# A change to a kernel

A Trainium2 kernel in raw Bass. Each change is traced through the code before it is run; then its result is given, and at the end why.

## The inputs

From the reference program:

~~~python
D_MODEL = 1024
BATCH = 1
SEQ = 512
DEPTH = 2
GRID_W = 64
CTX_LEN = 256
Q_BLOCK = 128
ROPE_BASE = 10000.0
EPS = 1e-6
NEG_INF = -1e30
MLA_HEADS = 8
MLA_Q_RANK = 256
MLA_KV_RANK = 128
MLA_NOPE = 64
MLA_ROPE = 32
MLA_V = 64
SWA_HEADS = 8
SWA_KV_HEADS = 2
SWA_DIM = 64
SWA_WINDOW = 128
NA_HEADS = 8
NA_DIM = 64
NA_KH = 8
NA_KW = 16
GQA_HEADS = 4
GQA_KV_HEADS = 2
GQA_DIM = 128
D_FF = 2816
CONV_W = 3
EVEN_MLA_IN = MLA_Q_RANK + MLA_KV_RANK + MLA_ROPE
EVEN_SWA_IN = (SWA_HEADS + 2 * SWA_KV_HEADS) * SWA_DIM
EVEN_IN = EVEN_MLA_IN + EVEN_SWA_IN
EVEN_MIX = MLA_HEADS * MLA_V + SWA_HEADS * SWA_DIM
ODD_NA_IN = 3 * NA_HEADS * NA_DIM
ODD_GQA_IN = (GQA_HEADS + 2 * GQA_KV_HEADS) * GQA_DIM
ODD_IN = ODD_NA_IN + ODD_GQA_IN
ODD_MIX = NA_HEADS * NA_DIM + GQA_HEADS * GQA_DIM
kernel_name = 'hybrid_mla_swa_natten_gqa_convffn_prefix'
~~~

The reference program's inputs, by name, type and shape:

~~~text
x: float32 [1, 512, 1024]
c: float32 [1, 1024]
ctx: float32 [1, 256, 1024]
c_ctx: float32 [1024]
ada_w: float32 [2, 1024, 6144]
ada_b: float32 [2, 6144]
pre_mix_g: float32 [2, 1024]
post_mix_g: float32 [2, 1024]
pre_ffn_g: float32 [2, 1024]
post_ffn_g: float32 [2, 1024]
ffn_up: float32 [2, 1024, 5632]
ffn_conv_w: float32 [2, 3, 2816]
ffn_conv_b: float32 [2, 2816]
ffn_down: float32 [2, 2816, 1024]
even_w_in: float32 [1, 1024, 1184]
even_w_out: float32 [1, 1024, 1024]
mla_q_norm_g: float32 [1, 256]
mla_w_uq: float32 [1, 256, 768]
mla_kv_norm_g: float32 [1, 128]
mla_w_ukv: float32 [1, 128, 1024]
swa_sink: float32 [1, 8]
odd_w_in: float32 [1, 1024, 2560]
odd_w_out: float32 [1, 1024, 1024]
na_rpb: float32 [1, 8, 15, 31]
gqa_q_g: float32 [1, 128]
gqa_k_g: float32 [1, 128]
~~~

## The kernel

This version passes the check below. Parts that the changes do not touch are left out, as marked.

~~~python
import math
from contextlib import ExitStack
import concourse.bass as bass
import numpy as np
from concourse import mybir
P = 128
D = 1024
LAT, CTX = 512, 256
ROWS = LAT + CTX
LT, NT = LAT // P, ROWS // P
KC = D // P
GRID_W = 64
EPS = 1e-6
NEG = -1e30
Q_RANK, KV_RANK, ROPE_D, NOPE = 256, 128, 32, 64
MLA_IN = Q_RANK + KV_RANK + ROPE_D
MLA_D = NOPE + ROPE_D
EVEN_IN, ODD_IN = 1184, 2560
FF = 2816
FT = FF // P
# ... lines 21 to 24 left out
WIDE = 512
WIDES = 2 * D // WIDE
TZ_W = 2 * GRID_W - 1
NA_ROWS = 14
class Chain:
    def __init__(self, eng, sem):
        self.eng, self.sem, self.n, self.term = eng, sem, 0, 0
    def inc(self, instruction):
        instruction.then_inc(self.sem, 1)
        self.n += 1
    def wait(self):
        self.eng.wait_ge(self.sem, self.term + self.n)
def run_loop(eng, first, last, body, chain=None, growth=0):
    if last <= first:
        return
    if last == first + 1:
        body(first)
        return
    with eng.Fori(first, last) as i:
        if chain is not None:
            start = chain.n
            chain.term = (i - first) * growth if growth else 0
        body(i)
        if chain is not None:
            assert chain.n - start == growth, (chain.n - start, growth)
            chain.term, chain.n = 0, start + growth * (last - first)
# ... lines 51 to 79 left out
    def unit(self, t):
        if self.name in ("mla", "gqa"):
            return (t, (0, 3), (3, 3)) if t < LT else (t, (4, 1), (5, 1))
        if self.name == "na":
            return t, (0, LT), (LT, NT - LT)
        if t >= LT:
            return t, (LT, 0), (LT, NT - LT)
        lo = max(t - 1, 0)
        return t, (lo, min(t + 2, LT) - lo), (LT, NT - LT)
# ... lines 89 to 95 left out
def build(nc, I, C, out):
    fp32, f32r = mybir.dt.float32, mybir.dt.float32r
    ALU, ACT, AX = mybir.AluOpType, mybir.ActivationFunctionType, mybir.AxisListType
    ds = bass.ds
# ... lines 100 to 104 left out
    xs = [scratch(f"x_after_{n}", [ROWS, D]) for n in ("mix0", "ffn0", "mix1")]
# ... lines 106 to 108 left out
    with ctx:
        def sb(name, shape, dt=fp32):
            return ctx.enter_context(nc.sbuf_tensor(name, shape, dt))
        def sem(name):
            return ctx.enter_context(nc.semaphore(name))
        G_EL, Y_EL = FT * ROWS, NT * D
# ... lines 115 to 117 left out
        act_hi, act_lo = sb("act_hi", [P, KC, ROWS], f32r), sb("act_lo", [P, KC, ROWS], f32r)
        w_raw = sb("w_raw", [P, 2, 2048])
        w_hi, w_lo = sb("w_hi", [P, 2, 2048], f32r), sb("w_lo", [P, 2, 2048], f32r)
# ... lines 121 to 130 left out
        sinks, nsinks = sb("sinks", [P, 8]), sb("nsinks", [P, 8])
        ada_bias, ada_row = sb("ada_bias", [2, 2, ADA_COLS]), sb("ada_row", [2, 2, ADA_COLS])
# ... lines 133 to 139 stand in the diff
        rsum, rinv = sb("rsum", [P, 2, 2]), sb("rinv", [P, 2, 2])
        G = arena[:, 0:G_EL].rearrange("p (t r) -> p t r", t=FT)
        Y = arena[:, G_EL:G_EL + Y_EL].rearrange("p (t d) -> p t d", t=NT)
# ... lines 143 to 145 left out
        def kilo(n):
            return arena[:, n * D:(n + 1) * D]
# ... lines 148 to 154 stand in the diff
        wide_raw += [nc.alloc_sbuf_tensor_at(f"wide_raw{n}", [P, KC, WIDE], fp32, offset=act_at + n * 4 * KC * ROWS)
                     for n in range(2)]
        sel = sb("sel", [2, 2, P])
        at = [arena_at]
# ... lines 159 to 166 left out
        at[0] = at_end
# ... lines 168 to 201 left out
        def bank(b, n=512, off=0):
            return ps[:, b * 512 + off:b * 512 + off + n]
        c_in, const_in = sem("c_in"), sem("const_in")
# ... lines 205 to 210 stand in the diff
        mm_done = sem("mm_done")
        acc_evac = sem("acc_evac")
        t_done, t_hi, t_free = sem("t_done"), sem("t_hi"), sem("t_free")
        wide_in = [[sem(f"wide_in{n}{h}") for h in range(2)] for n in range(WIDES)]
        wide_bias, ident_in = sem("wide_bias"), sem("ident_in")
        spread, shift_out = sem("spread"), sem("shift_out")
# ... lines 217 to 223 stand in the diff
        stage_out = [sem(f"stage_out{i}") for i in range(4)]
# ... lines 225 to 235 left out
        g_hi, g_lo = sem("g_hi"), sem("g_lo")
# ... lines 237 to 251 left out
        ROWT = [NT, LT]
# ... lines 253 to 289 left out
        BASE, total = {}, dict.fromkeys("t th mm w ev st s tt pv hd y h xl xs mod gain nm nsq f g".split(), 0)
# ... lines 291 to 295 left out
        def base(name, what):
            return BASE[name][what]
        PV0 = OL0 = 1
        ADA_IN0 = list(range(8)) + list(range(14, 22))
        def ada_round(layer, g):
            if layer == 0:
                return base("in0", "t") + ADA_IN0[g - ADA_FIRST]
            return base("up0", "t") + g
        def at_least(eng, sem, value):
            if not (isinstance(value, int) and value <= 0):
                eng.wait_ge(sem, value)
# ... lines 307 to 309 left out
        def wait_apart(eng, *waits):
            for s, v in waits:
                eng.wait_ge(s, v)
                eng.sem_inc(passed, 1)
        NORMS = {
            "norm0": (None, (0, 1), (0, 0), None, ("pre_mix_g", 0), None, None),
            "norm1": ((0, 2), (0, 4), (0, 3), ("post_mix_g", 0), ("pre_ffn_g", 0), None, 0),
            "norm2": ((0, 5), (1, 1), (1, 0), ("post_ffn_g", 0), ("pre_mix_g", 1), 0, 1),
            "norm3": ((1, 2), (1, 4), (1, 3), ("post_mix_g", 1), ("pre_ffn_g", 1), 1, 2),
# ... lines 319 to 324 stand in the diff
            if k is None:
                return I["x"][0, t * P:(t + 1) * P, :] if t < LT else I["ctx"][0, (t - LT) * P:(t - LT + 1) * P, :]
# ... lines 327 to 330 left out
        def _(sp):
            def raw_free(u):
                at_least(sp, w_lo_done, u - 1)
            def k_unit(u, w, k0, kn, c0, cn):
# ... lines 335 to 337 left out
                if kn == 1:
                    for a, b in ((0, cn // 2), (cn // 2, cn)):
                        sp.dma_start(dst[:, 0, a:b], v[:, k0, c0 + a:c0 + b]).then_inc(w_in[u % 2], 16)
                else:
                    for a, b in ((0, kn // 2), (kn // 2, kn)):
                        sp.dma_start(dst[:, a:b, :], v[:, k0 + a:k0 + b, c0:c0 + cn]).then_inc(w_in[u % 2], 16)
            def up_unit(layer, t, slot):
                v = I["ffn_up"][layer].rearrange("(k p) c -> p k c", p=P)
# ... lines 346 to 355 stand in the diff
                b = I["ada_b"][layer:layer + 1, ds(g * ADA_COLS, ADA_COLS)]
                sp.dma_start(ada_bias[:, slot], b.to_broadcast([2, ADA_COLS])).then_inc(ada_in[slot], 16)
            def mod_loads(name):
# ... lines 359 to 362 left out
                for m, lc in enumerate((gate, scale, shift)):
                    if lc is None:
                        continue
                    for v in range(NORM_STREAMS[name]):
                        src = mods[lc[0], v:v + 1, lc[1] * D:(lc[1] + 1) * D]
                        sp.dma_start(mod_row[m][v], src.to_broadcast([P, D])).then_inc(mod_in, 16)
            def gain_loads(name):
                post, pre = NORMS[name][3:5]
                for n, g in enumerate((post, pre)):
                    if g is not None:
                        src = I[g[0]][g[1]:g[1] + 1, :]
# ... lines 374 to 486 left out
            for layer in range(2):
# ... lines 488 to 525 left out
                for half in range(2):
                    w0 = w_down + half * (FT // 2)
                    def down_trip(i):
                        for k in range(2):
                            wait_apart(sp, (w_lo_done, i * 2 + (w0 + k - 1)))
                            down_unit(layer, i * 4 + 2 * k, half, (w0 + k) % 2)
                    down_trip(0)
                    if layer == half == 0:
                        for k in range(2):
                            sp.wait_ge(t_free, ada_round(1, FT - 2 + k) + 1)
# ... lines 536 to 544 stand in the diff
                    w_in1 = base("in1", "w")
# ... lines 546 to 548 left out
                        k_unit(w_in1 + n, *units[n])
                sp.wait_ge(g_lo, base(f"down{layer}", "g") + FT)
                gain_loads(nf)
                x_moves(nf, range(2))
                if layer == 0:
                    k_unit(w_in1 + 2, *units[2])
                x_moves(nf, range(2, NORM_TILES[nf] + 2))
                if layer == 0:
                    for n in range(3, len(units) - 2):
                        k_unit(w_in1 + n, *units[n])
        @block.tensor
        def _(pe):
            mm = nc.tensor.matmul
# ... lines 562 to 590 left out
            def ada_across(r, slot, count):
                ring_free(r)
                pe.wait_ge(ada_summed, count)
                o = bank(6 + slot, ADA_COLS)[0:2, :]
                for v in range(2):
                    last = mm(o, stream[:, v, :], ada_sum[:, v, :], start=v == 0, stop=v == 1)
                last.then_inc(t_done, 1)
            def turn(r, rb, srcs, pn=P):
                if pn < P and not (isinstance(r, int) and r <= 1):
                    wait_apart(pe, (t_free, r - 1))
                else:
                    ring_free(r)
                for n, src in enumerate(srcs):
                    last = nc.tensor.transpose(bank(6 + rb % 2)[0:pn, n * P:(n + 1) * P], src, ident[:, :])
# ... lines 605 to 625 stand in the diff
            def unit_mm(slot, tiles, kn, n, lhs, k0, start, stop, wk0=0, after=None):
                wh = w_hi[:, slot, :]
                wl = w_lo[:, slot, :]
                for b, t in enumerate(tiles):
# ... lines 630 to 633 left out
                    for k in range(kn):
                        rows = slice(t * P, (t + 1) * P)
                        cols = slice((wk0 + k) * n, (wk0 + k + 1) * n)
# ... lines 637 to 641 left out
            def first_tile(layer, b):
                name = f"in{layer}"
                u = base(name, "w")
                _, cn, tiles = IN_CHUNKS[layer][0]
                if b == 0:
                    weights(u)
                if b in tiles:
                    unit_mm(u % 2, [b], 4, cn, (act_hi, act_lo), 0, True, False)
# ... lines 650 to 697 left out
            def attention(name, a):
# ... lines 699 to 792 left out
                for k in range(-1, last_step + 1):
# ... lines 794 to 807 left out
                    for i in range(len(a.preps)):
                        if a.prep_at[i] == u and p + 1 < a.pairs:
                            if i == 0:
                                prep_in(p + 1)
# ... lines 812 to 829 stand in the diff
                pe.wait_ge(t_free, base(name, "t"))
                pe.wait_ge(acc_evac, base(name, "ev"))
# ... lines 832 to 854 left out
                run_loop(pe, 1, FT // 2, lambda i: [tile(i, k, True) for k in range(2)])
            def feed_down(layer):
# ... lines 857 to 864 stand in the diff
                        pe.wait_ge(w_lo_done, i * 2 + (U0 + n + 1))
                        pe.wait_ge(g_lo, i * 2 + (G0 + n + 1))
                        s = n % 2
                        unit_mm(s, tiles, 2, 512, (act_hi, act_lo), 2 * s, start, stop)
                    unit(0, -1, start=True)
# ... lines 870 to 880 stand in the diff
            pe.wait_ge(sc_ready, 1)
            mm(bank(0, 2)[0:2, :], silu[:, 0, :], silu[:, 0, :], start=True, stop=True).then_inc(pv_done, 1)
# ... lines 883 to 888 left out
            norm_turns("norm0", lambda t: first_tile(0, t))
            in_projection(0)
# ... lines 891 to 905 stand in the diff
        def _(act):
            A = nc.scalar.activation
            own = Chain(act, act_self)
            for dst, src in CVEC:
                act.dma_start(dst, src, allow_slow_non_contiguous=True).then_inc(c_in, 16)
            act.wait_ge(c_in, 16)
            A(cexp[:, :, :], cvec[:, :, :], ACT.Exp, scale=-1.0).then_inc(act_self, 1)
            own.n += 1
            for dst, src in FIRST:
                act.dma_start(dst, src, allow_slow_non_contiguous=True).then_inc(ident_in, 16)
# ... lines 916 to 942 stand in the diff
                            act.wait_ge(x_added, base(name, "y") + q + 1)
                            src = x_new[q % 2]
                        else:
# ... lines 946 to 958 stand in the diff
                    if between is not None:
                        between(n)
                    done += tiles_of[n]
                    act.wait_ge(mm_done, done)
# ... lines 963 to 1027 left out
                outputs(a.pairs - 1)
# ... lines 1029 to 1044 stand in the diff
                cols = ROWS if layer == 0 else LAT
                act.wait_ge(x_added, base(name, "y"))
                def tile(i, k, size, free):
                    wait_apart(act, (mm_done, i * 4 + (M0 + 2 * k + (2 if layer == 0 else 1))),
# ... lines 1049 to 1051 left out
                    A(c, ps[:, 3 * k * 512:3 * k * 512 + cols], ACT.Identity,
                      scale=prm[:, 0, 1:2], bias=prm[:, 0, 3:4]).then_inc(centre, 1)
# ... lines 1054 to 1067 stand in the diff
                H = FT // 2
                def g_split(chunk, s):
                    A(act_hi[:, 2 * s:2 * s + 2, 0:cols], G[:, ds(chunk, 2), 0:cols], ACT.Copy).then_inc(g_hi, 1)
                act.wait_ge(mm_done, M0)
                act.wait_ge(gated, base(name, "f"))
                for n in range(2):
                    g_split(2 * n, n)
                def step(i, k, half, c, w=1024, g=True):
# ... lines 1076 to 1082 stand in the diff
                    if g:
                        m = n + 2 - (H if n + 2 >= H and half is None else 0)
                        g_split(i * 4 + 2 * ((n + 2) % H if half is None else n + 2 - half * H), n % 2)
                run_loop(act, 0, 4, lambda i: [step(i, k, 0, 0) for k in range(2)])
                step(0, 0, 0, 8)
# ... lines 1088 to 1099 stand in the diff
                A(mod_row[2][v][:, n * WIDE:(n + 1) * WIDE], bank(b, WIDE), ACT.Copy).then_inc(shift_out, 1)
            for dst, src in CONSTS:
                act.dma_start(dst, src, allow_slow_non_contiguous=True).then_inc(const_in, 16)
# ... lines 1103 to 1107 left out
            projection_splits(sizes, 0, 0, [NT] * 6 + [2 * NT] * 2, latents)
# ... lines 1109 to 1126 stand in the diff
            V = nc.vector
            own = Chain(dve, dve_self)
            def minus_hi(out_, full, hi, sem_):
                V.tensor_sub(out_, full, hi.bitcast(fp32)).then_inc(sem_, 1)
            def split_lo(u, s, n):
                dve.wait_ge(w_hi_done, u + 1)
                minus_hi(w_lo[:, s, 0:n], w_raw[:, s, 0:n], w_hi[:, s, 0:n], w_lo_done)
# ... lines 1134 to 1138 left out
            def modulation(name):
                gate, scale = NORMS[name][:2]
                y, h = gate is not None, scale is not None
                streams = range(NORM_STREAMS[name])
                dve.wait_ge(mod_in, 16 * (base(name, "mod") + len(streams) * (y + 2 * h)))
# ... lines 1144 to 1150 stand in the diff
            def ada_multiply(slot, use):
                dve.wait_ge(ada_in[slot], use * 32)
                for k in range(KC):
                    for v in range(2):
# ... lines 1155 to 1160 left out
                        else:
                            ins = V.tensor_scalar(ada_sum[:, v, :], w, x, None, ALU.mult)
                        if k == KC - 1 and v == 1:
# ... lines 1164 to 1202 stand in the diff
                a, b = (t[:, 0:nh * 2 * w].rearrange("p (h s w) -> p h s w", h=nh, s=2) for t in tmp)
# ... lines 1204 to 1333 left out
            def attention(name, a):
# ... lines 1335 to 1390 left out
                for k in range(-1, last_step + 1):
# ... lines 1392 to 1407 left out
                    for i in range(len(a.preps)):
                        if a.prep_at[i] == u and p + 1 < a.pairs:
# ... lines 1410 to 1419 stand in the diff
                full = layer == 0
                cols = ROWS if full else LAT
                for s in range(2):
                    dve.wait_ge(x_st[s], 16 * base(name, "xs") // 2)
                if full:
                    ada_multiply(0, ADA_USES + 1)
                def tile(i, k, size, ada=full):
# ... lines 1427 to 1434 left out
                    for a, b in segments:
                        last = V.scalar_tensor_tensor(out=c[:, a:b - 1], in0=g[:, a + 1:b], scalar=prm[:, 0, 2:3],
# ... lines 1437 to 1448 left out
                run_loop(dve, 0, FT // 2 - 1, lambda i: [tile(i, k, 2048) for k in range(2)], own,
# ... lines 1450 to 1464 stand in the diff
                    n = c + k
                    if w:
                        split_lo(i * 2 + (U0 + n + 2), n % 2, w)
                    if g:
                        g_split(i * 2 + (n + 2), i * 4 + 2 * ((n + 2) % H if half is None else n + 2 - half * H),
                                n % 2)
# ... lines 1471 to 1477 left out
                step(0, 0, 9, None)
# ... lines 1479 to 1489 stand in the diff
                own.inc(V.memset(stream[:, v, v:v + 1], 1.0))
            own.wait()
            V.memset(mhalf[:, :], -0.5).then_inc(o_lo, 1)
# ... lines 1493 to 1504 left out
            def wide_scale(n):
                for v in range(2):
                    b = 2 * n + v
                    cols = slice(n * WIDE - D, (n + 1) * WIDE - D)
# ... lines 1509 to 1516 left out
            dve.wait_ge(gain_in, 16 * (base("norm0", "gain") + 1))
# ... lines 1518 to 1541 stand in the diff
            Q = nc.gpsimd
            own = Chain(pool, pool_self)
            def ada_store(layer, r, slot, g):
                pool.wait_ge(t_free, r + 1)
                pool.dma_start(mods[layer, :, ds(g * ADA_COLS, ADA_COLS)], ada_row[:, slot, :])\
                    .then_inc(ada_out[slot], 16)
            def root(dst, src, n, sem_):
                own.inc(Q.tensor_scalar(dst, src, 1.0 / n, EPS, ALU.mult, ALU.add))
                own.wait()
                ins = Q.tensor_tensor(dst, dst, mhalf[:, 0:dst.shape[1]], ALU.pow)
                if sem_ is None:
                    own.inc(ins)
                    own.wait()
                else:
                    ins.then_inc(sem_, 1)
# ... lines 1557 to 1578 stand in the diff
                def stores(tiles, n, norm_widths, dst, latent=False):
                    tiles = list(tiles)
                    def rs():
# ... lines 1582 to 1584 left out
                        at = 0
# ... lines 1586 to 1684 left out
        rows, cols = (pos // GRID_W).astype(f32), (pos % GRID_W).astype(f32)
# ... lines 1686 to 1716 left out
~~~

## The check

Each version is built for the chip and then run in the instruction-level simulator with its race detector on. The run must end, and the outputs must be finite and agree with the reference within bounds. A version can fail by a data race, a semaphore race, a deadlock, NaN or inf, wrong values, a read of memory that it has not written, or a refusal by the build. The simulator fills memory that was never written with NaN and refuses most reads of bytes that still belong to an earlier tile.

## Change 1, to the kernel above

~~~diff
--- before.py
+++ after.py
@@ -133,7 +133,7 @@
         rpb = sb("rpb", [8 * 15, P])
         flag = sb("flag", [P, 1])
         mhalf = sb("mhalf", [P, 8])
-        ssy, ssx = sb("ssy", [P, NT]), sb("ssx", [P, NT])
+        ssy, ssx = sb("ssy", [P, 2, NT]), sb("ssx", [P, NT])
         rsy, rsx = sb("rsy", [P, NT]), sb("rsx", [P, NT])
         ssh, rsh = sb("ssh", [P, 2, 4]), sb("rsh", [P, 2, 4])
         nb, nb_loc = sb("nb", [P, 2, 2]), sb("nb_loc", [P, 2, 2])
@@ -148,7 +148,7 @@
         mod_row = [[kilo(2 * m + v) for v in range(2)] for m in range(3)]
         x_in = [kilo(6), kilo(7)]
         x_new = [kilo(8), kilo(9)]
-        h_tok = [kilo(10), kilo(11)]
+        h_tok = [kilo(10), kilo(11), kilo(14)]
         wide_row = arena[0:2, 8 * D:10 * D]
         wide_raw = [arena[:, 14 * D + n * KC * WIDE:14 * D + (n + 1) * KC * WIDE].rearrange("p (k c) -> p k c", k=KC)
                     for n in range(2)]
@@ -205,6 +205,7 @@
         passed = sem("passed")
         sc_ready, ada_summed = sem("sc_ready"), sem("ada_summed")
         w_in = [sem("w_in0"), sem("w_in1")]
+        w_in_late = [sem("w_in_late0"), sem("w_in_late1")]
         w_hi_done, w_lo_done = sem("w_hi_done"), sem("w_lo_done")
         ada_in = [sem("ada_in0"), sem("ada_in1")]
         ada_out = [sem("ada_out0"), sem("ada_out1")]
@@ -217,7 +218,7 @@
         mod_in, gain_in = sem("mod_in"), sem("gain_in")
         x_ld = [sem("x_ld0"), sem("x_ld1")]
         x_st = [sem("x_st0"), sem("x_st1")]
-        sum_y, rs_y, y_scaled, x_added = sem("sum_y"), sem("rs_y"), sem("y_scaled"), sem("x_added")
+        sum_y, rs_y, x_added = sem("sum_y"), sem("rs_y"), sem("x_added")
         sum_x, rs_x, h_scaled, h_ready = sem("sum_x"), sem("rs_x"), sem("h_scaled"), sem("h_ready")
         squares, head_rs = sem("squares"), sem("head_rs")
         staged = sem("staged")
@@ -319,6 +320,23 @@
             "norm4": ((1, 5), None, None, ("post_ffn_g", 1), None, 2, "out"),
         }
         NORM_TILES = {"norm0": NT, "norm1": N0, "norm2": NT, "norm3": N1, "norm4": N1}
+        LATE = 4
+        LATE_ORDER = [18, 20, 21, 19]
+        SPLIT_PLACE = {18: 20, 19: 21, 20: 18, 21: 19}
+        def split_place(n):
+            return SPLIT_PLACE.get(n, n)
+        def late_home(n):
+            return n % 2, (1024 if n >= FT - 2 else 0), 2 * (n % 2) + (4 if n >= FT - 2 else 0)
+        def out_order(T):
+            return [(0, 0), (1, 0), (0, 1), (1, 1)] + [(t, n) for t in range(2, T) for n in range(2)]
+        def last_mm(name, t):
+            T = NORM_TILES[name]
+            if "down" in AFTER[name]:
+                return base(name, "mm") - LATE * T + LATE * (t + 1)
+            return base(name, "mm") - 2 * T + out_order(T).index((t, 1)) + 1
+        def loads_less(u):
+            return 32 * (u >= base("in1", "w"))
+        AFTER = {"norm1": "out0", "norm2": "down0", "norm3": "out1", "norm4": "down1"}
         NORM_STREAMS = {"norm0": 2, "norm1": 2, "norm2": 2, "norm3": 1, "norm4": 1}
         def x_source(name, t):
             k = NORMS[name][5]
@@ -346,10 +364,11 @@
                 for half in range(2):
                     dst = w_raw[:, slot, half * 1024:(half + 1) * 1024].rearrange("p (k c) -> p k c", k=KC)
                     sp.dma_start(dst, v[:, :, ds(up_cols(t, half), P)]).then_inc(w_in[slot], 16)
-            def down_unit(layer, k, half, slot):
+            def down_unit(layer, k, half, slot, at=0):
                 for j in range(2):
                     src = I["ffn_down"][layer][ds((k + j) * P, P), half * 512:(half + 1) * 512]
-                    sp.dma_start(w_raw[:, slot, j * 512:(j + 1) * 512], src).then_inc(w_in[slot], 16)
+                    sp.dma_start(w_raw[:, slot, at + j * 512:at + (j + 1) * 512], src)\
+                        .then_inc((w_in_late if at else w_in)[slot], 16)
             def ada_unit(layer, g, slot):
                 v = I["ada_w"][layer].rearrange("(k p) c -> p k c", p=P)
                 sp.dma_start(ada_raw[:, slot], v[:, :, ds(g * ADA_COLS, ADA_COLS)]).then_inc(ada_in[slot], 16)
@@ -536,9 +555,15 @@
                             ada_unit(1, FT + k, k)
                             run_loop(sp, 1 + 2 * k, 3 + 2 * k, down_trip)
                     else:
-                        run_loop(sp, 1, FT // 4, down_trip)
-                    sp.wait_ge(w_lo_done, w0 + FT // 2 - 1 - 1)
-                    down_unit(layer, 4 * (FT // 4), half, (w0 + FT // 2 - 1) % 2)
+                        run_loop(sp, 1, FT // 4 - half, down_trip)
+                    if half:
+                        sp.wait_ge(w_lo_done, w_down + 19 - 1)
+                        down_unit(layer, 2 * (19 - FT // 2), half, 1)
+                        for n in (20, 21):
+                            down_unit(layer, 2 * (n - FT // 2), half, n % 2, 1024)
+                    else:
+                        sp.wait_ge(w_lo_done, w0 + FT // 2 - 1 - 1)
+                        down_unit(layer, 4 * (FT // 4), half, (w0 + FT // 2 - 1) % 2)
                 sp.wait_ge(g_lo, base(f"down{layer}", "g") + 16)
                 mod_loads(nf)
                 if layer == 0:
@@ -605,21 +630,23 @@
                 last.then_inc(t_done, 1)
             def weights(u):
                 pe.wait_ge(w_lo_done, u + 1)
-            def norm_turns(name, first_unit=None):
+            def norm_turn(name, t):
+                pe.wait_ge(h_ready, base(name, "h") + t + 1)
+                src = h_tok[t % (2 if name == "norm0" else 3)]
+                for half in range(2):
+                    r = base(name, "t") + 2 * t + half
+                    turn(r, r, [src[:, (4 * half + k) * P:(4 * half + k + 1) * P] for k in range(4)])
+            def norm_turns(name, first_unit=None, done=0):
                 T = NORM_TILES[name]
-                for t in range(T + (first_unit is not None)):
-                    if t and first_unit is not None:
-                        if t == T:
-                            pe.wait_ge(t_free, base(name, "t") + 2 * t)
-                            first_unit(t - 1)
-                            break
-                    pe.wait_ge(h_ready, base(name, "h") + t + 1)
-                    for half in range(2):
-                        r = base(name, "t") + 2 * t + half
-                        turn(r, r, [h_tok[t % 2][:, (4 * half + k) * P:(4 * half + k + 1) * P] for k in range(4)])
-                    if t and first_unit is not None:
-                        pe.wait_ge(t_free, base(name, "t") + 2 * t)
-                        first_unit(t - 1)
+                for t in range(done, T):
+                    norm_turn(name, t)
+                    if first_unit is not None:
+                        for q in range(t) if done and t == done else [t - 1] if t else []:
+                            pe.wait_ge(t_free, base(name, "t") + 2 * (q + 1))
+                            first_unit(q)
+                if first_unit is not None:
+                    pe.wait_ge(t_free, base(name, "t") + 2 * T)
+                    first_unit(T - 1)
             last_use = [0] * 6
             def bank_free(b):
                 at_least(pe, acc_evac, last_use[b])
@@ -812,18 +839,24 @@
                             prep(p + 1, i)
                 pv(last_step)
             def out_projection(layer):
-                name = f"out{layer}"
+                name, nm = f"out{layer}", ("norm1", "norm3")[layer]
                 u, ev = base(name, "w"), base(name, "ev")
-                tiles = range(ROWT[layer])
+                T = ROWT[layer]
+                tiles = range(T)
                 pe.wait_ge(o_lo, OL0 + base(name, "hd"))
-                for half in range(2):
-                    for n in range(2):
-                        weights(u)
-                        unit_mm(u % 2, tiles, 4, 512, (act_hi, act_lo), 4 * n, n == 0, n == 1)
-                        u += 1
-                    for b in tiles:
-                        last_use[b] = ev + b + 1
-                    ev += len(tiles)
+                for n in range(2):
+                    weights(u)
+                    unit_mm(u % 2, tiles, 4, 512, (act_hi, act_lo), 4 * n, n == 0, n == 1)
+                    u += 1
+                for b in tiles:
+                    last_use[b] = ev + b + 1
+                for t, n in out_order(T):
+                    weights(u + n)
+                    unit_mm((u + n) % 2, [t], 4, 512, (act_hi, act_lo), 4 * n, n == 0, n == 1)
+                    if n and t >= 3:
+                        norm_turn(nm, t - 3)
+                for b in tiles:
+                    last_use[b] = ev + T + b + 1
             def feed_up(layer):
                 name = f"up{layer}"
                 F0, U0, full = base(name, "f"), base(name, "w"), layer == 0
@@ -857,8 +890,14 @@
                 name = f"down{layer}"
                 U0, G0, ev = base(name, "w"), base(name, "g"), base(name, "ev")
                 tiles = range(ROWT[layer])
+                nf = ("norm2", "norm4")[layer]
                 pe.wait_ge(gated, base(name, "f"))
                 H = FT // 2
+                def late(t, n, stop):
+                    pe.wait_ge(w_lo_done, U0 + split_place(n) + 1)
+                    pe.wait_ge(g_lo, G0 + split_place(n) + 1)
+                    s, at, k0 = late_home(n)
+                    unit_mm(s, [t], 2, 512, (act_hi, act_lo), k0, False, stop, wk0=at // 512)
                 for half in range(2):
                     def unit(i, k, start=False, stop=False):
                         n = half * H + 1 + k
@@ -870,11 +909,18 @@
                     run_loop(pe, 0, 2, lambda i: [unit(i, k) for k in range(2)])
                     if layer == half == 0:
                         ada_across(ada_round(1, FT), 0, FT + 1)
-                    run_loop(pe, 2, (H - 3) // 2, lambda i: [unit(i, k) for k in range(2)])
-                    unit((H - 3) // 2, 0)
-                    if layer == half == 0:
-                        ada_across(ada_round(1, FT + 1), 1, FT + 2)
-                    unit((H - 3) // 2, 1, stop=True)
+                    run_loop(pe, 2, (H - 3) // 2 - half, lambda i: [unit(i, k) for k in range(2)])
+                    if half:
+                        for t in tiles:
+                            for n in LATE_ORDER:
+                                late(t, n, n == LATE_ORDER[-1])
+                            if nf == "norm2" and t >= 3:
+                                norm_turn(nf, t - 3)
+                    else:
+                        unit((H - 3) // 2, 0)
+                        if layer == half == 0:
+                            ada_across(ada_round(1, FT + 1), 1, FT + 2)
+                        unit((H - 3) // 2, 1, stop=True)
                     for b in tiles:
                         last_use[b] = ev + b + 1
                     ev += len(tiles)
@@ -891,15 +937,15 @@
             attention("mla", MLA)
             attention("swa", SWA)
             out_projection(0)
-            norm_turns("norm1")
+            norm_turns("norm1", done=NT - 3)
             feed_up(0)
             feed_down(0)
-            norm_turns("norm2", lambda t: first_tile(1, t))
+            norm_turns("norm2", lambda t: first_tile(1, t), done=NT - 3)
             in_projection(1)
             attention("na", NA)
             attention("gqa", GQA)
             out_projection(1)
-            norm_turns("norm3")
+            norm_turns("norm3", done=LT - 3)
             feed_up(1)
             feed_down(1)
         @block.scalar
@@ -916,27 +962,22 @@
             def split_hi(u, s, n, per=None):
                 A(w_hi[:, s, 0:n], w_raw[:, s, 0:n], ACT.Copy).then_inc(w_hi_done, 1)
             def w_loaded(u):
-                act.wait_ge(w_in[u % 2], 32 * (u // 2 + 1))
+                act.wait_ge(w_in[u % 2], 32 * (u // 2 + 1) - loads_less(u))
             def norm(name, late=None):
                 y, h = NORMS[name][0] is not None, NORMS[name][1] is not None
-                T = NORM_TILES[name]
+                T, depth = NORM_TILES[name], 3 if NORMS[name][0] is not None else 2
                 squared = []
                 def square(src, sum_, sem_, count):
                     n = len(squared)
                     if n >= 2:
                         act.wait_ge(*squared[n - 2])
                     squared.append((sem_, count))
-                    A(kilo(12 + n % 2), src, ACT.Square, accum_out=sum_).then_inc(sem_, 1)
-                if y and "g" in BASE[name]:
+                    A(kilo(12 + n % 2)[:, 0:src.shape[-1]], src, ACT.Square, accum_out=sum_).then_inc(sem_, 1)
+                if y:
                     act.wait_ge(g_lo, base(name, "g"))
-                for t in range(T + 2):
-                    if y and t < T:
-                        act.wait_ge(mm_done, base(name, "mm") - T + t + 1)
-                        A(Y[:, t, 512:1024], bank(t), ACT.Copy).then_inc(acc_evac, 1)
-                        act.wait_ge(acc_evac, base(name, "ev") - T + t + 1)
-                        square(Y[:, t, :], ssy[:, t:t + 1], sum_y, base(name, "y") + t + 1)
+                for t in range(T + depth):
                     if t == T and late is not None:
-                        late()
+                        late(0)
                     if h and 1 <= t <= T:
                         q = t - 1
                         if y:
@@ -946,13 +987,21 @@
                             act.wait_ge(x_ld[q % 2], 16 * (base(name, "xl") // 2 + q // 2 + 1))
                             src = x_in[q % 2]
                         square(src, ssx[:, q:q + 1], sum_x, base(name, "h") + q + 1)
-                    if h and t >= 2:
-                        q = t - 2
+                    if y and t < T:
+                        act.wait_ge(mm_done, last_mm(name, t))
+                        square(bank(t), ssy[:, 1, t:t + 1], sum_y, base(name, "y") + t + 1)
+                    if h and t >= depth:
+                        q = t - depth
                         for half in range(2):
                             r = base(name, "t") + 2 * q + half
                             act.wait_ge(t_done, r + 1)
                             A(act_hi[:, 4 * half:4 * half + 4, q * P:(q + 1) * P],
                               bank(6 + r % 2).rearrange("p (k r) -> p k r", k=4), ACT.Copy).then_inc(t_hi, 1)
+                if late is not None:
+                    late(1)
+            def first_half(t):
+                A(Y[:, t, 0:512], bank(t), ACT.Copy)
+                A(bank(t), bank(t), ACT.Square, accum_out=ssy[:, 0, t:t + 1]).then_inc(acc_evac, 1)
             def projection_splits(units, u0, mm0, tiles_of, between=None):
                 done = mm0
                 for n, size in enumerate(units):
@@ -1029,16 +1078,16 @@
             def out_projection(layer):
                 name = f"out{layer}"
                 T, mm0, u0 = ROWT[layer], base(name, "mm"), base(name, "w")
-                for n in range(3):
-                    if n == 1:
-                        for t in range(T):
-                            act.wait_ge(mm_done, mm0 + T + t + 1)
-                            A(Y[:, t, 0:512], bank(t), ACT.Copy).then_inc(acc_evac, 1)
-                    late_split(name, n, T, 2048)
-            def late_split(name, n, T, size):
-                act.wait_ge(mm_done, base(name, "mm") + (n + 1) * T)
-                w_loaded(base(name, "w") + n + 2)
-                split_hi(None, n % 2, size)
+                for n in range(2):
+                    act.wait_ge(mm_done, mm0 + (n + 1) * T)
+                    w_loaded(u0 + n + 2)
+                    split_hi(None, n % 2, 2048)
+                for t in range(T):
+                    first_half(t)
+            def next_split(name, n):
+                act.wait_ge(mm_done, base(name, "mm"))
+                w_loaded(base(name, "w") + n)
+                split_hi(None, n, 2048)
             def feed_up(layer):
                 name = f"up{layer}"
                 M0, U0, F0 = base(name, "mm"), base(name, "w"), base(name, "f")
@@ -1054,14 +1103,14 @@
                     act.wait_ge(taps, i * 2 + (F0 + k + 1))
                     A(c, c, ACT.Gelu_apprx_tanh).then_inc(gelu, 1)
                     act.wait_ge(mm_done, i * 4 + (M0 + 2 * k + 2))
-                    act.wait_ge(w_in[k], i * 32 + (32 * (U0 // 2) + 64))
+                    act.wait_ge(w_in[k], i * 32 + (32 * (U0 // 2) + 64 - loads_less(U0)))
                     split_hi(None, k, size)
                 for k in range(2):
                     tile(0, k, 2048, False)
                 run_loop(act, 1, FT // 2 - 1, lambda i: [tile(i, k, 2048, True) for k in range(2)])
                 for k in range(2):
                     tile(FT // 2 - 1, k, 1024, True)
-            def feed_down(layer, after):
+            def feed_down(layer):
                 name = f"down{layer}"
                 T, cols = ROWT[layer], (ROWS if layer == 0 else LAT)
                 M0, U0, G0, W0 = base(name, "mm"), base(name, "w"), base(name, "g"), base(name, "w")
@@ -1076,7 +1125,7 @@
                     n = c + k
                     done = (mm_done, i * (2 * T) + (M0 + (n + 1) * T))
                     if w:
-                        wait_apart(act, done, (w_in[n % 2], i * 32 + 32 * ((U0 + n + 2) // 2 + 1)))
+                        wait_apart(act, done, (w_in[n % 2], i * 32 + 32 * ((U0 + n + 2) // 2 + 1) - loads_less(U0)))
                         split_hi(None, n % 2, w)
                     else:
                         wait_apart(act, done)
@@ -1088,12 +1137,17 @@
                 step(0, 0, None, 9)
                 for t in range(T):
                     act.wait_ge(mm_done, M0 + 10 * T + t + 1)
-                    A(Y[:, t, 0:512], bank(t), ACT.Copy).then_inc(acc_evac, 1)
+                    first_half(t)
                 step(0, 0, None, 10)
-                run_loop(act, 0, 4, lambda i: [step(i, k, 1, 11) for k in range(2)])
-                step(0, 0, 1, 19)
-                if after:
-                    late_split(name, FT - 2, T, after)
+                run_loop(act, 0, 2, lambda i: [step(i, k, 1, 11) for k in range(2)])
+                step(0, 0, 1, 15)
+                for n in (20, 21):
+                    act.wait_ge(w_in_late[n % 2], 32 * (layer + 1))
+                    s, at, k0 = late_home(n)
+                    A(w_hi[:, s, at:at + 1024], w_raw[:, s, at:at + 1024], ACT.Copy).then_inc(w_hi_done, 1)
+                    A(act_hi[:, k0:k0 + 2, 0:cols], G[:, 2 * (n - H):2 * (n - H) + 2, 0:cols], ACT.Copy).then_inc(g_hi, 1)
+                for n in (16, 17):
+                    step(0, 0, 1, n)
             for b in range(4):
                 act.wait_ge(spread, b + 1)
                 n, v = b // 2, b % 2
@@ -1109,18 +1163,18 @@
             attention("mla", MLA)
             attention("swa", SWA)
             out_projection(0)
-            norm("norm1", lambda: late_split("out0", 3, NT, 2048))
+            norm("norm1", lambda n: next_split("up0", n))
             feed_up(0)
-            feed_down(0, 2048)
-            norm("norm2", lambda: late_split("down0", FT - 1, NT, 2048))
+            feed_down(0)
+            norm("norm2", lambda n: next_split("in1", n))
             tiles = [len(c[2]) for c in IN_CHUNKS[1] for _ in range(2)]
             projection_splits([2048] * 10, base("in1", "w"), base("in1", "mm"), tiles)
             attention("na", NA)
             attention("gqa", GQA)
             out_projection(1)
-            norm("norm3", lambda: late_split("out1", 3, LT, 2048))
+            norm("norm3", lambda n: next_split("up1", n))
             feed_up(1)
-            feed_down(1, None)
+            feed_down(1)
             norm("norm4")
         @block.vector
         def _(dve):
@@ -1144,7 +1198,8 @@
                 dve.wait_ge(gain_in, 16 * (base(name, "gain") + y + h))
                 for v in streams:
                     if y:
-                        own.inc(V.tensor_mul(mod_row[0][v], mod_row[0][v], h_tok[0]))
+                        own.inc(V.scalar_tensor_tensor(out=mod_row[0][v], in0=mod_row[0][v], scalar=math.sqrt(D),
+                                                       in1=h_tok[0], op0=ALU.mult, op1=ALU.mult))
                     if h:
                         own.inc(V.scalar_tensor_tensor(out=mod_row[1][v], in0=mod_row[1][v], scalar=1.0,
                                                        in1=h_tok[1], op0=ALU.add, op1=ALU.mult))
@@ -1164,39 +1219,67 @@
                             ins.then_inc(ada_summed, 1)
                         else:
                             own.inc(ins)
-            def norm(name, late=None):
-                y, h = NORMS[name][0] is not None, NORMS[name][1] is not None
-                T, T0, H0, Y0 = NORM_TILES[name], base(name, "t"), base(name, "h"), base(name, "y")
+            def first_norm():
+                T, T0, H0 = NT, base("norm0", "t"), base("norm0", "h")
                 own.wait()
                 for t in range(T + 2):
-                    if y and t < T:
-                        dve.wait_ge(rs_y, Y0 + t + 1)
-                        V.scalar_tensor_tensor(out=Y[:, t, :], in0=Y[:, t, :], scalar=rsy[:, t:t + 1],
-                                               in1=mod_row[0][t // LT], op0=ALU.mult, op1=ALU.mult)\
-                            .then_inc(y_scaled, 1)
-                    if t == T and late is not None:
-                        late()
-                    if h and 1 <= t <= T:
+                    if 1 <= t <= T:
                         q = t - 1
                         dve.wait_ge(rs_x, H0 + q + 1)
                         if q >= 2:
                             dve.wait_ge(t_done, T0 + 2 * (q - 2) + 2)
-                        src = x_new[q % 2] if y else x_in[q % 2]
-                        V.scalar_tensor_tensor(out=h_tok[q % 2], in0=src, scalar=rsx[:, q:q + 1],
-                                               in1=mod_row[1][q // LT], op0=ALU.mult, op1=ALU.mult)\
-                            .then_inc(h_scaled, 1)
-                    if h and t >= 2:
-                        q = t - 2
-                        for half in range(2):
-                            r = T0 + 2 * q + half
-                            dve.wait_ge(t_hi, base(name, "th") + 2 * q + half + 1)
-                            cols = (slice(None), slice(4 * half, 4 * half + 4), slice(q * P, (q + 1) * P))
-                            minus_hi(act_lo[cols], bank(6 + r % 2).rearrange("p (k r) -> p k r", k=4),
-                                     act_hi[cols], t_free)
+                        scale_h("norm0", q, x_in[q % 2], h_tok[q % 2])
+                    if t >= 2:
+                        split_h("norm0", t - 2)
+                    if 1 <= t <= T:
+                        shift_h("norm0", t - 1, h_tok[(t - 1) % 2])
+            def scale_h(name, q, x, h):
+                V.scalar_tensor_tensor(out=h, in0=x, scalar=rsx[:, q:q + 1], in1=mod_row[1][q // LT],
+                                       op0=ALU.mult, op1=ALU.mult).then_inc(h_scaled, 1)
+            def shift_h(name, q, h):
+                dve.wait_ge(h_scaled, base(name, "h") + q + 1)
+                V.tensor_add(h, h, mod_row[2][q // LT]).then_inc(h_ready, 1)
+            def split_h(name, q):
+                for half in range(2):
+                    r = base(name, "t") + 2 * q + half
+                    dve.wait_ge(t_hi, base(name, "th") + 2 * q + half + 1)
+                    cols = (slice(None), slice(4 * half, 4 * half + 4), slice(q * P, (q + 1) * P))
+                    minus_hi(act_lo[cols], bank(6 + r % 2).rearrange("p (k r) -> p k r", k=4), act_hi[cols], t_free)
+            def gate_first_half(name):
+                T, E0 = NORM_TILES[name], base(name, "ev") - 2 * NORM_TILES[name]
+                own.wait()
+                for t in range(T):
+                    dve.wait_ge(acc_evac, E0 + t + 1)
+                    own.inc(V.tensor_mul(Y[:, t, 0:512], Y[:, t, 0:512], mod_row[0][t // LT][:, 0:512]))
+            def norm(name, late=None):
+                h, T, T0 = NORMS[name][1] is not None, NORM_TILES[name], base(name, "t")
+                H0, Y0, xl, st = (base(name, k) for k in ("h", "y", "xl", "xs"))
+                own.wait()
+                for t in range(T + 3):
+                    if t < T:
+                        dve.wait_ge(sum_y, Y0 + t + 1)
+                        V.tensor_mul(Y[:, t, 512:1024], bank(t), mod_row[0][t // LT][:, 512:1024]).then_inc(acc_evac, 1)
+                    if t == T and late is not None:
+                        late(0)
                     if h and 1 <= t <= T:
                         q = t - 1
-                        dve.wait_ge(h_scaled, H0 + q + 1)
-                        V.tensor_add(h_tok[q % 2], h_tok[q % 2], mod_row[2][q // LT]).then_inc(h_ready, 1)
+                        dve.wait_ge(rs_x, H0 + q + 1)
+                        if q >= 3:
+                            dve.wait_ge(t_done, T0 + 2 * (q - 3) + 2)
+                        scale_h(name, q, x_new[q % 2], h_tok[q % 3])
+                    if t < T:
+                        dve.wait_ge(acc_evac, base(name, "ev") - T + t + 1)
+                        dve.wait_ge(rs_y, Y0 + t + 1)
+                        dve.wait_ge(x_ld[t % 2], 16 * (xl // 2 + t // 2 + 1))
+                        at_least(dve, x_st[t % 2], 16 * (st // 2 + t // 2))
+                        V.scalar_tensor_tensor(out=x_new[t % 2], in0=Y[:, t, :], scalar=rsy[:, t:t + 1],
+                                               in1=x_in[t % 2], op0=ALU.mult, op1=ALU.add).then_inc(x_added, 1)
+                    if h and 1 <= t <= T:
+                        shift_h(name, t - 1, h_tok[(t - 1) % 3])
+                    if h and t >= 3:
+                        split_h(name, t - 3)
+                if late is not None:
+                    late(1)
             def apply_rope(view, tile, w, sem_):
                 nh = view.shape[1]
                 x = view.rearrange("p h (s w) -> p h s w", s=2)
@@ -1410,10 +1493,12 @@
                             prep(p + 1, i)
                 outputs(a.pairs - 1)
             def out_projection(layer):
-                for n in range(3):
+                name = ("norm1", "norm3")[layer]
+                for n in range(2):
                     split_lo(base(f"out{layer}", "w") + n + 2, n % 2, 2048)
                     if n == 0:
-                        modulation(("norm1", "norm3")[layer])
+                        modulation(name)
+                gate_first_half(name)
             def feed_up(layer):
                 name = f"up{layer}"
                 M0, U0, F0, T0 = (base(name, k) for k in ("mm", "w", "f", "t"))
@@ -1450,15 +1535,16 @@
                          2 * (2 + 2 * KC - 1) if full else 2)
                 for k in range(2):
                     tile(FT // 2 - 1, k, 1024, full and k == 0)
-            def feed_down(layer, after):
+            def feed_down(layer):
                 name = f"down{layer}"
                 cols = ROWS if layer == 0 else LAT
                 U0, G0 = base(name, "w"), base(name, "g")
                 H = FT // 2
-                def g_split(n, chunk_, s):
+                def g_split(n, chunk_, s, k0=None):
                     dve.wait_ge(g_hi, n + (G0 + 1))
-                    minus_hi(act_lo[:, 2 * s:2 * s + 2, 0:cols], G[:, ds(chunk_, 2), 0:cols],
-                             act_hi[:, 2 * s:2 * s + 2, 0:cols], g_lo)
+                    k0 = 2 * s if k0 is None else k0
+                    minus_hi(act_lo[:, k0:k0 + 2, 0:cols], G[:, ds(chunk_, 2), 0:cols],
+                             act_hi[:, k0:k0 + 2, 0:cols], g_lo)
                 for n in range(2):
                     g_split(n, 2 * n, n)
                 def step(i, k, c, half, w=1024, g=True):
@@ -1479,11 +1565,16 @@
                 step(0, 0, 10, None)
                 if layer == 0:
                     ada_evac(ada_round(1, FT + 1), 1, ADA_USES + ADA_UNITS // 2)
-                run_loop(dve, 0, 4, lambda i: [step(i, k, 11, 1) for k in range(2)])
-                step(0, 0, 19, 1)
-                if after:
-                    split_lo(U0 + FT, 0, after)
+                run_loop(dve, 0, 2, lambda i: [step(i, k, 11, 1) for k in range(2)])
+                step(0, 0, 15, 1)
+                for n in LATE_ORDER[1:3] + [18, 19]:
+                    s, at, k0 = late_home(n)
+                    place = split_place(n)
+                    dve.wait_ge(w_hi_done, U0 + place + 1)
+                    minus_hi(w_lo[:, s, at:at + 1024], w_raw[:, s, at:at + 1024], w_hi[:, s, at:at + 1024], w_lo_done)
+                    g_split(place, 2 * (n - H), s, k0)
                 modulation(("norm2", "norm4")[layer])
+                gate_first_half(("norm2", "norm4")[layer])
             own.inc(V.memset(stream[:, :, :], 0.0))
             own.wait()
             for v in range(2):
@@ -1518,24 +1609,24 @@
             for n in range(2, WIDES):
                 wide_scale(n)
             dve.wait_ge(shift_out, 4)
-            norm("norm0")
+            first_norm()
             dve.wait_ge(const_in, CONST_IN)
             own.inc(V.tensor_scalar(nsinks[:, :], sinks[:, :], -1.0, None, ALU.mult))
             in_projection(0)
             attention("mla", MLA)
             attention("swa", SWA)
             out_projection(0)
-            norm("norm1", lambda: split_lo(base("up0", "w") + 1, 1, 2048))
+            norm("norm1", lambda n: split_lo(base("up0", "w") + n, n, 2048))
             feed_up(0)
-            feed_down(0, 2048)
-            norm("norm2", lambda: split_lo(base("in1", "w") + 1, 1, 2048))
+            feed_down(0)
+            norm("norm2", lambda n: split_lo(base("in1", "w") + n, n, 2048))
             in_projection(1)
             attention("na", NA)
             attention("gqa", GQA)
             out_projection(1)
-            norm("norm3", lambda: split_lo(base("up1", "w") + 1, 1, 2048))
+            norm("norm3", lambda n: split_lo(base("up1", "w") + n, n, 2048))
             feed_up(1)
-            feed_down(1, None)
+            feed_down(1)
             norm("norm4")
         @block.gpsimd
         def _(pool):
@@ -1557,22 +1648,17 @@
             def norm(name):
                 y, h = NORMS[name][0] is not None, NORMS[name][1] is not None
                 T, Y0, H0 = NORM_TILES[name], base(name, "y"), base(name, "h")
-                xl, st = base(name, "xl"), base(name, "xs")
                 for t in range(T + 1):
-                    if y and t < T:
-                        pool.wait_ge(sum_y, Y0 + t + 1)
-                        root(rsy[:, t:t + 1], ssy[:, t:t + 1], D, rs_y)
                     if h and t:
                         q = t - 1
                         pool.wait_ge(sum_x, H0 + q + 1)
                         root(rsx[:, q:q + 1], ssx[:, q:q + 1], D, rs_x)
                     if y and t < T:
-                        pool.wait_ge(y_scaled, Y0 + t + 1)
-                        pool.wait_ge(x_ld[t % 2], 16 * (xl // 2 + t // 2 + 1))
-                        if t >= 2 and h:
-                            pool.wait_ge(h_scaled, H0 + t - 1)
-                        at_least(pool, x_st[t % 2], 16 * (st // 2 + t // 2))
-                        Q.tensor_add(x_new[t % 2], x_in[t % 2], Y[:, t, :]).then_inc(x_added, 1)
+                        pool.wait_ge(sum_y, Y0 + t + 1)
+                        r = rsy[:, t:t + 1]
+                        own.inc(Q.tensor_scalar(r, ssy[:, 0, t:t + 1], ssy[:, 1, t:t + 1], D * EPS, ALU.add, ALU.add))
+                        own.wait()
+                        Q.tensor_tensor(r, r, mhalf[:, 0:1], ALU.pow).then_inc(rs_y, 1)
             def in_projection(layer):
                 name = f"in{layer}"
                 done, q, nsq = [base_staged[layer]], [base(name, "st")], [base(name, "nsq")]
~~~

### Trace

1. The diff, in order:
- `ssy` gains a halves axis; `h_tok` gains `kilo(14)`; `w_in_late` is added and `y_scaled` dropped.
- Tables for late units 18 to 21, `out_order`, `last_mm`, `loads_less`.
- SP: `down_unit` gets `at`; half 1 sends units 20 and 21 to columns 1024.. of `w_raw`.
- PE: `norm_turn` is split out; the out and down projections finish tile by tile, with transposes between.
- ACT: `norm` squares `bank(t)` directly; `first_half`; `next_split` replaces `late_split`; `feed_down` is reordered and loses `after`.
- DVE: `first_norm`, `gate_first_half`, and a new `norm` that takes the gating and residual add; `feed_down` loses `after`.
- Pool: only the roots remain.

2. Late down units. SP half 1: `down_trip(0)`, then trips 1 to 3, load n=11..18; 19 follows with chunk 2*(19-11)=16 and wait `w_down + 18`, which means unit 17 is split. Units 20 and 21 enter columns 1024..2047, last read for the up units. ACT: `run_loop(act, 0, 2, ...)` covers n=11..14 and splits 13..16; step 15 splits 17; then 20, 21; then steps 16 and 17 split 18 and 19. The places are 20→18, 21→19, 18→20, 19→21, equal to `SPLIT_PLACE`. DVE takes `LATE_ORDER[1:3] + [18, 19]`, the same order. PE runs 11, 12..15, 16..17, then 18, 20, 21, 19 per tile. These agree.

3. Load counts. Units 20 and 21 take 32 from each parity of `w_in` per layer. `loads_less` subtracts 32 from in1 on, and `w_in_late` is awaited at 32 and then 64. The counts match.

4. Is `mm_done` counted correctly? `feed_down` waits `M0 + (n + 1) * T`, so each unit increments once per tile, stopping or not. Out: 4T in all, and the last 2T follow `out_order`. For T=6, `(0,1)` has index 2, so tile 0 waits for base−12+3. Down: four per tile, matching `LATE`. This closes.

5. `first_half`: Copy has no increment; Square overwrites `bank(t)` and increments `acc_evac`. Does that cover the Copy's write of Y? The Trainium skill calls ScalarE's queue strict FIFO, which alone is not a completion promise. The printed DVE code `for a, b in segments: last = ...` also appears to count only its last instruction, though the lines that follow are left out. The point stays a small possible risk. The Square's operands are 4-byte PSUM and SBUF, legal for ScalarE.

6. The gate: rsy = (s0+s1+D·EPS)^−0.5 and the gate row carries sqrt(D), so the product is the old 1/sqrt(mean+EPS). `gate_first_half` waits `ev - 2T + t + 1`; the second half is multiplied after `sum_y`, then `acc_evac` is awaited at ev−T+t+1. The values are right.

7. `h_tok[2]`: `kilo(14)` is elements 14336..15359, inside G (16896 elements) and below Y. In norm2 it is written after all g splits, since ACT waits `g_lo` at base "g". Its reuse at q≥3 waits `t_done` of q−3. This closes.

8. Norm1 order: after `(3,1)` PE turns tile 0, and ACT at t=3 squares bank 3 before waiting for that turn. Tile 0's `act_hi` columns are rewritten only after all of tile 0's matmuls. No cycle appears there.

9. Removed splits. The old ACT and DVE `feed_down(0, 2048)` ended with the split of unit U0+22, which is in1's unit 0: `if after: split_lo(U0 + FT, 0, after)`. That stood before norm2. It now comes from `norm("norm2", lambda n: split_lo(base("in1", "w") + n, n, 2048))` under `if t == T and late is not None: late(0)`, with T=6. Who depended on the earlier place?

10. SP's tail for layer 0 is unchanged: `x_moves(nf, range(2))`, then `k_unit(w_in1 + 2, *units[2])`, then `x_moves(nf, range(2, NORM_TILES[nf] + 2))`. Unit w_in1+2 goes to the raw slot holding in1's unit 0. The guard is `raw_free(u)`: `at_least(sp, w_lo_done, u - 1)`. For this unit it needs `w_lo_done` ≥ w_in1+1, which is in1's unit 0 split by DVE.
The call of `raw_free` in `k_unit` would be in left-out lines 335 to 337. The printed call has no other wait between it and the load, and without a guard the load would overwrite a slot still waiting to be split.

11. Can SP reach the later x moves? The down layer leaves `w_lo_done` at w_in1+0 (22 splits). The next increment is DVE's `late(0)` at t=6. Running DVE's norm2:
- t=0 and t=1: `x_ld[0]` and `x_ld[1]`, first loads, issued in `x_moves(nf, range(2))`. `x_added` reaches Y0+2.
- t=2: `dve.wait_ge(x_ld[0], 16 * (xl // 2 + 2))` needs tile 2's load, and `x_st[0]` needs tile 0's store. With T+2 trips in all, and the store reusing `x_new[0]`, both belong to trips from 2 on.
SP issues those trips after the `k_unit`, so it waits for w_in1+1; DVE waits at t=2 and never reaches t=6.

12. Can another engine break the cycle? `w_lo_done` is incremented by `split_lo` and `minus_hi` on DVE only. ACT's `late(0)` is also at t=6; ACT stops at t=3, where it waits for tile 2's `x_added`. Pool no longer adds. PE stops for a later `h_ready`. In the version before, DVE split unit 0 before norm2, so SP passed.
The body of `x_moves` is left out, but two trips cannot hold the loads of six tiles through two `x_in` buffers, so some needed load lies behind the `k_unit` in any case.

13. Weighing. The arithmetic, counts and late-unit order hold; the unannounced Copy of step 5 is only a possible race. The cycle of steps 10 to 12 does not depend on timing: SP waits for a split that DVE makes at t=6, and DVE waits at t=2 for a load queued behind SP's wait. The forecast is a hang in norm2, with the left-out guard line the main uncertainty.

Verdict before the run: it deadlocks (chance of passing: 9 in 100).

### Result

The version deadlocked.

~~~text
DeadlockException: Deadlock detected!
simulate(): machine quiescent with 17 timeline(s) still parked — deadlock:
  core 0 I-11584: parked on SemWait { wait: SyncWait { sync_type: semaphore, id: 134, ant_name: Some("x_ld0"), wait_mode: sem_ge_imm, wait_value: Some(128), wait_reg: None }, receive_overhead_ns: 11 }
  core 0 I-13294: parked on SemWait { wait: SyncWait { sync_type: semaphore, id: 141, ant_name: Some("sum_x"), wait_mode: sem_ge_imm, wait_value: Some(15), wait_reg: None }, receive_overhead_ns: 35 }
  core 0 I-5086: parked on SemWait { wait: SyncWait { sync_type: semaphore, id: 144, ant_name: Some("h_ready"), wait_mode: sem_ge_imm, wait_value: Some(14), wait_reg: None }, receive_overhead_ns: 12 }
[cut]
~~~

## Trying a fix

Steps 10 to 12 found it: the message's `x_ld0` at 128 is norm2's tile 2, 16 * (6 + 1 + 1). `sum_x` at 15 and `h_ready` at 14 follow. The repair must queue those x moves before `k_unit(w_in1 + 2)`, which keeps both splits at `late`.

~~~diff
--- before.py
+++ after.py
@@ -576,9 +576,7 @@
                 gain_loads(nf)
                 x_moves(nf, range(2))
-                if layer == 0:
-                    k_unit(w_in1 + 2, *units[2])
                 x_moves(nf, range(2, NORM_TILES[nf] + 2))
                 if layer == 0:
-                    for n in range(3, len(units) - 2):
+                    for n in range(2, len(units) - 2):
                         k_unit(w_in1 + n, *units[n])
         @block.tensor
~~~

With all x moves queued first, DVE reaches t=6 and `late(0)`, whose split lets PE's `first_tile` and then SP's load of unit w_in1+2 go on. The order of loads and their totals stay the same. The transposes of tiles 0 to 3 need no split of in1, so no new cycle shows. The risks are faults the hang hid: the Copy without an increment in `first_half`, the layer 1 path, and the left-out body of `x_moves`. Chance of passing: 80 in 100.

The patched version passed the check.

The run confirms that the queue order on SP was the fault; it does not bear on a chip, where the patched version was not run. The patch cures the cycle and keeps every wait. It gives up the place of unit w_in1+2's load ahead of the last x moves. So the try's "The order of loads and their totals stay the same" holds for the totals and for the weight loads among themselves, but not for the order of weight loads against x moves. That no x move waits on that load rested on the left-out body of `x_moves`.

## Why change 1 failed

A queue runs its waits in order, so a load that a loop needs must not stand behind a wait which only a later trip of that loop satisfies.

Before the change, `if after: split_lo(U0 + FT, 0, after)` split unit 0 of in1 ahead of norm2, so SP's guard was met whatever norm2 did.

The semaphore waits themselves form the cycle, and the Trainium skill's page on hangs lists an unsatisfiable set of waits as a cause. A chip would likely hang too; not run.

The trace in hindsight. The forecast was right. Steps 9 to 12 decided it: they followed the moved split to `late(0)`, SP's need for `w_in1 + 1`, and DVE stopping at t=2.

Steps 10 to 12 rested on the left-out call of `raw_free` and the left-out body of `x_moves`; moving the `k_unit` behind the x moves made the patched version pass, which supports both readings. Step 5's uncounted Copy in `first_half` also stands in the patched version, whose run reported no race.

To carry over. When a change moves a weight split to a later trip of a loop, check each queue that waits on that split for loads standing behind the wait which the loop needs before that trip.
